# Final output scaling: part of the first token half moved to GpSimd, with its factor copied out of PSUM and the stores reordered

A Trainium2 kernel in raw Bass, reviewed for correctness before it was run.

## The reference

~~~python
import jax, jax.numpy as jnp
from jax import lax
import numpy as np
D_MODEL = 2048
BATCH = 1
SEQ = 256
DEPTH = 1
DEC_BATCH = 1
DEC_SEQ = 64
PAST_LEN = 128
CHUNK = 64
WINDOW = 128
WIN_CHUNKS = WINDOW // CHUNK
HEAD_DIM = 64
ATTN_WIDTH = D_MODEL // 2
N_Q_HEADS = ATTN_WIDTH // HEAD_DIM
N_KV_HEADS = N_Q_HEADS // 4
GQA_GROUP = N_Q_HEADS // N_KV_HEADS
KV_WIDTH = N_KV_HEADS * HEAD_DIM
POOL_WINDOWS = (2, 4, 8, 16)
N_POOL_GROUPS = len(POOL_WINDOWS)
POOL_WIDTH = D_MODEL - ATTN_WIDTH
POOL_GROUP_WIDTH = POOL_WIDTH // N_POOL_GROUPS
POOL_HIST = max(POOL_WINDOWS) - 1
D_FF = 4 * D_MODEL
PLE_DIM = 256
IN_WIDTH = ATTN_WIDTH + 2 * KV_WIDTH + POOL_WIDTH + 2 * D_MODEL
NORM_EPS = 1e-6
MASK_VALUE = -1e30
kernel_name = "chunk_causal_swa_sink_pool_hybrid_step"
def rmsnorm(x, g):
    xf = x.astype(jnp.float32)
    xf = xf * lax.rsqrt(jnp.mean(xf * xf, axis=-1, keepdims=True) + NORM_EPS)
    return (xf * g.astype(jnp.float32)).astype(x.dtype)
def alibi_slopes():
    h = np.arange(1, N_Q_HEADS + 1, dtype=np.float32)
    slopes = np.power(np.float32(2.0), -8.0 * h / N_Q_HEADS).astype(np.float32)
    return jnp.asarray(slopes).reshape(N_KV_HEADS, GQA_GROUP)
def block_attn(q, k, v, q_pos, k_pos, sinks):
    s = jnp.einsum('bnqkgd,bnskd->bnkgqs', q, k).astype(jnp.float32) * (HEAD_DIM ** -0.5)
    dist = jnp.abs(q_pos[:, :, None] - k_pos[:, None, :]).astype(jnp.float32)
    s = s - alibi_slopes()[None, None, :, :, None, None] * dist[None, :, None, None]
    qc = q_pos // CHUNK
    kc = k_pos // CHUNK
    valid = ((k_pos[:, None, :] >= 0)
             & (kc[:, None, :] <= qc[:, :, None])
             & (kc[:, None, :] > qc[:, :, None] - WIN_CHUNKS))
    s = jnp.where(valid[None, :, None, None], s, MASK_VALUE)
    sink = jnp.broadcast_to(sinks.astype(jnp.float32).reshape(N_KV_HEADS, GQA_GROUP)[None, None, :, :, None, None],
                            s.shape[:-1] + (1,))
    probs = jax.nn.softmax(jnp.concatenate([s, sink], axis=-1), axis=-1)[..., :-1]
    return jnp.einsum('bnkgqs,bnskd->bnqkgd', probs.astype(v.dtype), v)
def window_attention(q, k, v, hist_k, hist_v, sinks):
    bsz, L = q.shape[0], q.shape[1]
    if hist_k is None:
        nc = L // CHUNK
        qb = q.reshape(bsz, nc, CHUNK, N_KV_HEADS, GQA_GROUP, HEAD_DIM)
        kc = k.reshape(bsz, nc, CHUNK, N_KV_HEADS, HEAD_DIM)
        vc = v.reshape(bsz, nc, CHUNK, N_KV_HEADS, HEAD_DIM)
        pad = jnp.zeros_like(kc[:, :1])
        kb = jnp.concatenate([jnp.concatenate([pad, kc[:, :-1]], axis=1), kc], axis=2)
        vb = jnp.concatenate([jnp.concatenate([pad, vc[:, :-1]], axis=1), vc], axis=2)
        q_pos = jnp.arange(L, dtype=jnp.int32).reshape(nc, CHUNK)
        k_pos = jnp.concatenate([q_pos - CHUNK, q_pos], axis=1)
        new_k, new_v = k[:, -WINDOW:], v[:, -WINDOW:]
    else:
        qb = q.reshape(bsz, 1, L, N_KV_HEADS, GQA_GROUP, HEAD_DIM)
        k_all = jnp.concatenate([hist_k, k], axis=1)
        v_all = jnp.concatenate([hist_v, v], axis=1)
        kb, vb = k_all[:, None], v_all[:, None]
        q_pos = (PAST_LEN + jnp.arange(L, dtype=jnp.int32))[None]
        k_pos = jnp.concatenate([PAST_LEN - WINDOW + jnp.arange(WINDOW, dtype=jnp.int32),
                                 q_pos[0]])[None]
        new_k, new_v = k_all[:, -WINDOW:], v_all[:, -WINDOW:]
    out = block_attn(qb, kb, vb, q_pos, k_pos, sinks)
    return out.reshape(bsz, L, ATTN_WIDTH), new_k, new_v
def pool_mix(u, hist, pos0):
    L = u.shape[1]
    xp = jnp.concatenate([hist, u], axis=1).astype(jnp.float32)
    cs = jnp.concatenate([jnp.zeros_like(xp[:, :1]), jnp.cumsum(xp, axis=1)], axis=1)
    pos = pos0 + jnp.arange(L, dtype=jnp.int32)
    parts = []
    for g, w in enumerate(POOL_WINDOWS):
        sl = slice(g * POOL_GROUP_WIDTH, (g + 1) * POOL_GROUP_WIDTH)
        total = cs[:, POOL_HIST + 1:, sl] - cs[:, POOL_HIST + 1 - w:POOL_HIST + 1 - w + L, sl]
        cnt = jnp.minimum(w, pos + 1).astype(jnp.float32)
        parts.append(total / cnt[None, :, None])
    mean = jnp.concatenate(parts, axis=-1)
    return (mean - u.astype(jnp.float32)).astype(u.dtype)
def trunk_layer(h, p, hist_k, hist_v, hist_u, pos0, lw):
    bsz, L, _ = h.shape
    n1 = rmsnorm(h, lw['g_mix'])
    z = n1 @ lw['w_in']
    o = np.cumsum([0, ATTN_WIDTH, KV_WIDTH, KV_WIDTH, POOL_WIDTH, D_MODEL, D_MODEL])
    q = z[..., o[0]:o[1]].reshape(bsz, L, N_Q_HEADS, HEAD_DIM)
    k = z[..., o[1]:o[2]].reshape(bsz, L, N_KV_HEADS, HEAD_DIM)
    v = z[..., o[2]:o[3]].reshape(bsz, L, N_KV_HEADS, HEAD_DIM)
    u = z[..., o[3]:o[4]]
    g_a = z[..., o[4]:o[5]]
    g_b = z[..., o[5]:o[6]]
    a, new_k, new_v = window_attention(q, k, v, hist_k, hist_v, lw['sinks'])
    a = a @ lw['w_branch_a']
    if hist_u is None:
        hist_u = jnp.zeros((bsz, POOL_HIST, POOL_WIDTH), u.dtype)
        new_u = u[:, -POOL_HIST:]
    else:
        new_u = jnp.concatenate([hist_u, u], axis=1)[:, -POOL_HIST:]
    d = pool_mix(u, hist_u, pos0).reshape(bsz, L, N_POOL_GROUPS, POOL_GROUP_WIDTH)
    d = jnp.einsum('blgc,gce->blge', d, lw['pool_group_w']).reshape(bsz, L, POOL_WIDTH)
    b = (d * lw['pool_scale']) @ lw['w_branch_b']
    m = jax.nn.sigmoid(g_a) * a + jax.nn.sigmoid(g_b) * b
    h = h + m @ lw['w_out']
    hid = rmsnorm(h, lw['g_mlp']) @ lw['w_up']
    h = h + jnp.square(jax.nn.relu(hid)) @ lw['w_down']
    gate = jax.nn.sigmoid(rmsnorm(h, lw['g_ple']) @ lw['w_ple_gate'])
    e = rmsnorm((p @ lw['w_ple_proj']).astype(h.dtype), lw['g_ple_post'])
    h = h + gate * e
    return h, new_k, new_v, new_u
def setup_inputs(seed: int = 0) -> dict:
    key = jax.random.key(seed)
    ks = jax.random.split(key, 24)
    nrm = lambda k, shape, s=1.0: (jax.random.normal(k, shape, jnp.float32) * s)
    gain = lambda k, shape: 1.0 + 0.1 * jax.random.normal(k, shape, jnp.float32)
    return {
        'x_prompt': nrm(ks[0], (BATCH, SEQ, D_MODEL)),
        'x_sample': nrm(ks[1], (DEC_BATCH, DEC_SEQ, D_MODEL)),
        'cache_k': nrm(ks[2], (DEPTH, DEC_BATCH, WINDOW, N_KV_HEADS, HEAD_DIM)),
        'cache_v': nrm(ks[3], (DEPTH, DEC_BATCH, WINDOW, N_KV_HEADS, HEAD_DIM)),
        'state_pool': nrm(ks[4], (DEPTH, DEC_BATCH, POOL_HIST, POOL_WIDTH)),
        'p_prompt': nrm(ks[5], (DEPTH, BATCH, SEQ, PLE_DIM)),
        'p_sample': nrm(ks[6], (DEPTH, DEC_BATCH, DEC_SEQ, PLE_DIM)),
        'g_mix': gain(ks[7], (DEPTH, D_MODEL)),
        'w_in': nrm(ks[8], (DEPTH, D_MODEL, IN_WIDTH), D_MODEL ** -0.5),
        'attn_sinks': nrm(ks[9], (DEPTH, N_Q_HEADS), 0.5),
        'w_branch_a': nrm(ks[10], (DEPTH, ATTN_WIDTH, D_MODEL), ATTN_WIDTH ** -0.5),
        'pool_group_w': nrm(ks[11], (DEPTH, N_POOL_GROUPS, POOL_GROUP_WIDTH, POOL_GROUP_WIDTH), POOL_GROUP_WIDTH ** -0.5),
        'pool_scale': gain(ks[12], (DEPTH, POOL_WIDTH)),
        'w_branch_b': nrm(ks[13], (DEPTH, POOL_WIDTH, D_MODEL), POOL_WIDTH ** -0.5),
        'w_out': nrm(ks[14], (DEPTH, D_MODEL, D_MODEL), D_MODEL ** -0.5),
        'g_mlp': gain(ks[15], (DEPTH, D_MODEL)),
        'w_up': nrm(ks[16], (DEPTH, D_MODEL, D_FF), D_MODEL ** -0.5),
        'w_down': nrm(ks[17], (DEPTH, D_FF, D_MODEL), D_FF ** -0.5),
        'g_ple': gain(ks[18], (DEPTH, D_MODEL)),
        'w_ple_gate': nrm(ks[19], (DEPTH, D_MODEL, D_MODEL), D_MODEL ** -0.5),
        'w_ple_proj': nrm(ks[20], (DEPTH, PLE_DIM, D_MODEL), PLE_DIM ** -0.5),
        'g_ple_post': gain(ks[21], (DEPTH, D_MODEL)),
        'g_final': gain(ks[22], (D_MODEL,)),
    }
def reference(x_prompt, x_sample, cache_k, cache_v, state_pool, p_prompt, p_sample,
              g_mix, w_in, attn_sinks, w_branch_a, pool_group_w, pool_scale, w_branch_b,
              w_out, g_mlp, w_up, w_down, g_ple, w_ple_gate, w_ple_proj, g_ple_post, g_final):
    hp, hs = x_prompt, x_sample
    kp_l, vp_l, up_l, ksl, vsl, usl = [], [], [], [], [], []
    for i in range(DEPTH):
        lw = {'g_mix': g_mix[i], 'w_in': w_in[i], 'sinks': attn_sinks[i],
              'w_branch_a': w_branch_a[i], 'pool_group_w': pool_group_w[i],
              'pool_scale': pool_scale[i], 'w_branch_b': w_branch_b[i], 'w_out': w_out[i],
              'g_mlp': g_mlp[i], 'w_up': w_up[i], 'w_down': w_down[i], 'g_ple': g_ple[i],
              'w_ple_gate': w_ple_gate[i], 'w_ple_proj': w_ple_proj[i], 'g_ple_post': g_ple_post[i]}
        hp, kp, vp, up = trunk_layer(hp, p_prompt[i], None, None, None, 0, lw)
        hs, kk, vv, uu = trunk_layer(hs, p_sample[i], cache_k[i], cache_v[i], state_pool[i], PAST_LEN, lw)
        kp_l.append(kp); vp_l.append(vp); up_l.append(up)
        ksl.append(kk); vsl.append(vv); usl.append(uu)
    y_prompt = rmsnorm(hp, g_final)
    y_sample = rmsnorm(hs, g_final)
    new_k_prompt = jnp.stack(kp_l, 0)
    new_v_prompt = jnp.stack(vp_l, 0)
    new_pool_prompt = jnp.stack(up_l, 0)
    new_k_sample = jnp.stack(ksl, 0)
    new_v_sample = jnp.stack(vsl, 0)
    new_pool_sample = jnp.stack(usl, 0)
    return (y_prompt, y_sample, new_k_prompt, new_v_prompt, new_pool_prompt,
            new_k_sample, new_v_sample, new_pool_sample)
_drawn_inputs = setup_inputs
def setup_inputs(seed=0):
    import zlib
    import numpy as np
    out = dict(_drawn_inputs(seed))
    spreads = {}
    factors = {'attn_sinks': 8.0, 'g_ple': 4.642}
    for name, (base, spread) in spreads.items():
        noise = np.random.default_rng([zlib.crc32(name.encode()), seed]).standard_normal(out[name].shape)
        drawn = base * np.exp(spread * noise) if base else spread * noise
        out[name] = __import__('jax').numpy.asarray(drawn.astype(out[name].dtype))
    for name, factor in factors.items():
        out[name] = (out[name] * factor).astype(out[name].dtype)
    return out
~~~

## The kernel before

This version passed the check below.

Parts that the change does not touch are left out, as marked.

~~~python
from contextlib import ExitStack, contextmanager
import concourse.bass as bass
from concourse import mybir
ALU = mybir.AluOpType
ACT = mybir.ActivationFunctionType
AX = mybir.AxisListType
F32 = mybir.dt.float32
F32R = mybir.dt.float32r
P = 128
D = 2048
SEQ, DEC = 256, 64
T = DEC + SEQ
CHUNK = 64
HD = 64
NH, NKV = 16, 4
FF = 4 * D
PLE = 256
POOL_W = (16, 8, 4, 2)
HIST = max(POOL_W) - 1
EPS = 1e-6
MASK = -1e30
KD = D // P
KA = KD // 2
KP = PLE // P
NPAIR = NKV * HD // P
QPP = KA // NPAIR
FB = 4
KF = FF // P // FB
TILES = 16
UNIT = TILES * P
HALF = UNIT // 2
RAW = 4
SPLIT = 4
BANKS = 4
AHEAD = 2
SPLIT_AFTER = 4
U_FIRST = 0
U_KV = U_FIRST + 1
U_Q = U_KV + 2 * NPAIR
U_U = U_Q + KA
U_POOL = U_U + KA
U_MIX = U_POOL + 1
MIX = 6
U_OUT = U_MIX + KA * MIX
U_P0 = U_OUT + KD
U_MLP = U_P0 + 1
U_LAST = U_MLP + (FB - 1) * 2 * KF
U_GATE = U_LAST + 2 * KF
UNITS = U_GATE + KD
C_U = U_U - U_KV
C_POOL = C_U + KA
C_MIX = C_POOL + KA
C_OUT = C_MIX + KA * 8
C_P0 = C_OUT + KD
C_MLP = C_P0 + KD // 2
C_LAST = C_MLP + (FB - 1) * 2 * KF
C_GATE = C_LAST + 2 * KF
assert RAW == 4 and not any(c % BANKS for c in (C_U, C_POOL, C_MIX, C_OUT, C_P0, C_MLP, C_LAST, C_GATE))
STORED_FIRST = U_LAST - 1
def stored(u):
    return STORED_FIRST if u == U_FIRST else u - 1 if u < U_LAST else u
KX = 3 * CHUNK + SEQ
NB = T // CHUNK
KEYS = 2 * CHUNK
def window(b):
    return 0 if b == 0 else CHUNK * (b + 1)
PL = 2 * HIST + T
PL_S, PL_P = HIST, 2 * HIST + DEC
GROUPS = [(b, p) for p in range(NPAIR) for b in range(NB)]
NG = len(GROUPS)
STEPS = NG + 3
PAIR = QPP * CHUNK
assert PAIR == QPP // 2 * KEYS and NG % 2 == 0
U_STEP = U_Q + QPP
assert U_STEP + STEPS - 1 == U_POOL
DOUBLINGS = [POOL_W[c * P * len(POOL_W) // (KA * P)].bit_length() - 1 for c in range(KA)]
C_OWN = KA // 2
DOUBLED = [sum(DOUBLINGS[:c + 1]) for c in range(KA)]
@contextmanager
def fours(eng, first, end):
    with eng.Fori(0, (end - first) // 4, 1) as k:
        yield k * 4 + first
PARTS = ((0, T // 2), (T // 2, T))
LASTS = (KD - 2, KD - 1)
NLAST = len(LASTS)
TP = T // 2
NB_LAST = 2
X_PARTS = 8
HALVED = 3
WARM = 8
FIRST_PIECES = (0, HALF // 2, HALF)
SUM_AT = 12
Y_PIECES = ((0, 1), (1, 2), *((c, c + 2) for c in range(2, KD, 2)))
SUM_IN_LAST = 6
def small_ready(eng, used, full, u, n, o):
    if o % 4 == 3:
        eng.wait_ge(used, 2 * u + o // 4 + 1)
    else:
        eng.wait_ge(full, 6 * n + 3 * (o // 4) + o % 4 + 1)
def encoder_step(nc, x, cache_k, cache_v, hist, p_in, weights, gains, post_scale, sinks, alibi,
                 inv_count, ident_in, y, kv_prompt, kv_sample, pool_out):
    ctx = ExitStack()
    with ctx:
        def sb(name, cols, dt=F32, on=ctx):
            return on.enter_context(nc.sbuf_tensor(name, [P, cols], dt))
        def psum(name):
            return ctx.enter_context(nc.psum_tensor(name, [P, 512], F32))
        def sem(name):
            return ctx.enter_context(nc.semaphore(name))
        raw = sb("raw", RAW * UNIT)
        w_hi = sb("w_hi", SPLIT * HALF, F32R)
        w_lo = sb("w_lo", SPLIT * HALF, F32R)
        xa = sb("xa", 2 * KD * T, F32R)
        xa_hi, xa_lo = xa[:, 0:KD * T], xa[:, KD * T:2 * KD * T]
        xa_both = xa[:, :].rearrange("p (s c t) -> p s c t", s=2, c=KD)
        h = sb("h", KD * T)
        kx = h[:, KA * T:KA * T + NPAIR * KX]
        vx = h[:, KA * T + NPAIR * KX:KA * T + 2 * NPAIR * KX]
        with ExitStack() as first:
# ... lines 120 to 160 left out
        G_MIX, G_MLP, G_PLE, G_POST, G_FIN = range(5)
# ... lines 162 to 179 left out
        sm_ps = ctx.enter_context(nc.psum_tensor("sm_ps", [P, 2 * 512], F32))
# ... lines 181 to 184 left out
        spill = nc.dram_tensor("e_spill", (P, KA * T), F32, kind="Internal").ap()
# ... lines 186 to 232 left out
        at_t, at_tc = sem("at_t"), sem("at_tc")
        at_o = sem("at_o")
        at_h, at_l = sem("at_h"), sem("at_l")
        ms = sem("ms")
        mv = sem("mv")
        ml = sem("ml")
        fh, fl = sem("fh"), sem("fl")
        fs, fa = sem("fs"), sem("fa")
        hc = sem("hc")
        zero = sem("zero")
        eh, el = sem("eh"), sem("el")
        e_s, e_add = sem("e_s"), sem("e_add")
        uh, ul = sem("uh"), sem("ul")
        gs = sem("gs")
        gv = sem("gv")
        last_sq = sem("last_sq")
        spread = sem("spread")
        yv = sem("yv")
        half_set, last_root = sem("half_set"), sem("last_root")
        part_pre, part_gate = sem("part_pre"), sem("part_gate")
        part_mul, part_sum = sem("part_mul"), sem("part_sum")
        part_sq, part_add = sem("part_sq"), sem("part_add")
        part_out, part_low_in = sem("part_out"), sem("part_low_in")
        y_out_b = sem("y_out_b")
        CONSTS = 16 * (8 + 4 * NPAIR)
        block = ctx.enter_context(nc.Block())
        def y_part(t, part, c, end):
            a, z = PARTS[part]
            return t[:, :].rearrange("p (c t) -> p c t", c=KD)[:, c:end, a:z]
        @block.sync
        def _(sp):
            def load(u, stored_at, slot):
                nc.sync.dma_start(raw[:, slot * UNIT:(slot + 1) * UNIT],
                                  weights[bass.ds(stored_at * P, P), :]).then_inc(raw_in[slot], 16)
            def load_part(u, a, z, done):
                at = stored(u) * P
                nc.sync.dma_start(raw[:, u * UNIT + a:u * UNIT + z], weights[at:at + P, a:z]).then_inc(done, 16)
            def load_x(i):
                n = KD * T // X_PARTS
                nc.sync.dma_start(h[:, i * n:(i + 1) * n], x[:, i * n:(i + 1) * n]).then_inc(x_in[i], 16)
            for a, z, done in zip(FIRST_PIECES, (*FIRST_PIECES[1:], UNIT), (quarter_in, first_in[0], raw_in[0])):
                load_part(U_FIRST, a, z, done)
            load_x(0)
            load_x(1)
            load_part(1, 0, HALF, first_in[1])
            for i in range(2, 5):
                load_x(i)
            load_part(1, HALF, UNIT, raw_in[1])
            for i in range(5, X_PARTS):
# ... lines 282 to 296 left out
            for n in range(4):
                side, odd = divmod(n, 2)
                to, of = (slice(h * CHUNK, (h + 1) * CHUNK) for h in (odd, side))
                nc.sync.dma_start(sink_in[to, side * KA:(side + 1) * KA], sinks[of, :]).then_inc(const_in, 16)
            sp.wait_ge(used, 2)
            load(RAW, stored(RAW), 0)
            for u in range(RAW + 1, 2 * RAW):
                sp.wait_ge(lo_done, 2 * (u - RAW))
                load(u, stored(u), u % RAW)
            sp.wait_ge(ev_dve, KA // 2)
            sp.wait_ge(ev_act, KA // 2)
            nc.sync.dma_start(spill, e_first[:, :]).then_inc(spilled, 16)
            tail_at = U_LAST - (U_LAST - RAW) % RAW
            with fours(sp, 2 * RAW, tail_at) as u:
                for s in range(RAW):
                    sp.wait_ge(lo_done, 2 * u + (2 * s - 2 * RAW))
                    load(u + s, u + (s - 1), s)
            for u in range(tail_at, U_LAST):
                sp.wait_ge(lo_done, 2 * (u - RAW))
                load(u, stored(u), u % RAW)
            with fours(sp, U_LAST, UNITS) as u:
                for s in range(RAW):
                    sp.wait_ge(lo_done, 2 * u + (2 * s - 2 * RAW))
                    load(u + s, u + s, (U_LAST + s) % RAW)
            def store(part, i, done):
                c, end = Y_PIECES[i]
                sp.wait_ge(yv, part * len(Y_PIECES) + i + 1)
                nc.sync.dma_start(y_part(y, part, c, end), y_part(h, part, c, end)).then_inc(done, 16)
            for i in range(len(Y_PIECES)):
                store(0, i, y_out)
            for i in range(1, len(Y_PIECES), 2):
                store(1, i, y_out)
            sp.wait_ge(y_out, 16 * (len(Y_PIECES) + len(Y_PIECES) // 2))
        @block.gpsimd
        def _(pool):
            nc.gpsimd.memset(odd_sum, 0.0).then_inc(xodd, 1)
            for n in range(KD // 2):
                pool.wait_ge(xs, 2 * n + 2)
                pool.wait_ge(xodd, n + 1)
                nc.gpsimd.tensor_tensor(odd_sum, odd_sum, x_square(2 * n + 1), ALU.add).then_inc(xodd, 1)
            pool.wait_ge(xodd, KD // 2 + 1)
            def embedding_square(n, src, square):
                if n:
                    pool.wait_ge(e_add, n)
                nc.gpsimd.tensor_tensor(square[:, :], src, src, ALU.mult).then_inc(e_s, 1)
                pool.wait_ge(e_s, n + 1)
                nc.gpsimd.tensor_tensor(esum[:, :], esum[:, :], square[:, :], ALU.add).then_inc(e_add, 1)
            pool.wait_ge(ml, 2)
            pool.wait_ge(taken, U_Q - U_KV)
            for c in range(KA):
                if c % 2:
                    pool.wait_ge(ev_act, c // 2 + 1)
                else:
                    pool.wait_ge(ev_dve, c // 2 + 1)
                embedding_square(c, e_first[:, tt(c)], e_sq_first)
            pool.wait_ge(const_in, CONSTS)
            for n in range(4):
                if n:
                    pool.wait_ge(sink_done, n)
                side, odd = divmod(n, 2)
                rows = slice(odd * CHUNK, (odd + 1) * CHUNK)
# ... lines 358 to 361 left out
            def probabilities(g):
                pool.wait_ge(at_r, g + 1)
                pg = prob[:, (g % 3) * QPP * KEYS:(g % 3 + 1) * QPP * KEYS].rearrange("p (c k) -> p c k", c=QPP)
                of = rec[:, g * QPP:(g + 1) * QPP].unsqueeze(2).broadcast_to([P, QPP, KEYS])
                nc.gpsimd.tensor_tensor(pg, pg, of, ALU.mult).then_inc(at_p, 1)
            pool.wait_ge(sink_done, 4)
            for g in range(U_U - U_STEP - 1):
                probabilities(g)
            n = 0
            for c in range(KA):
# ... lines 372 to 374 left out
                    continue
                src = pline[:, (c % 2) * PL:(c % 2 + 1) * PL]
                pool.wait_ge(line_a, c + 1)
                pool.wait_ge(taken, C_U + c + 1)
                for k in range(DOUBLINGS[c]):
                    s = 1 << k
                    if k == 0 and c >= 2:
                        pool.wait_ge(p_d, 2 * c - 2)
                    if k == 1 and c:
                        pool.wait_ge(p_d, 2 * c)
                    dst = pacc[:, (n % 2) * PL:(n % 2 + 1) * PL]
                    if n:
                        pool.wait_ge(dbl, n)
                    nc.gpsimd.tensor_tensor(dst[:, 2 * s - 1:PL], src[:, 2 * s - 1:PL], src[:, s - 1:PL - s],
                                            ALU.add).then_inc(dbl, 1)
                    n += 1
                    src = dst
                    if k == min(2, DOUBLINGS[c]) - 1 and U_U - U_STEP - 1 + c < NG:
                        probabilities(U_U - U_STEP - 1 + c)
            for c in range(KA):
                pool.wait_ge(taken, C_P0 + c + 1)
                embedding_square(KA + c, e[:, tt(c)], e_sq)
            nc.gpsimd.memset(minus_half[:, :], -0.5).then_inc(half_set, 1)
            pool.wait_ge(half_set, 1)
            for part in range(2):
                cols = slice(part * NB_LAST, (part + 1) * NB_LAST)
                pool.wait_ge(n_var, 5 + part)
                nc.gpsimd.tensor_tensor(last_r[:, cols], last_var[:, cols], minus_half[:, cols],
                                        ALU.pow).then_inc(last_root, 1)
        @block.tensor
        def _(pe):
            def unit(u, parity, chunk, bank, depth, x_hi, x_lo, moving=None, ready=None, inner=False, spare={}):
                for t in range(TILES):
                    o, k = divmod(t, depth)
                    half = t // 8
                    if t % 8 == 0:
                        pe.wait_ge(lo_done, 2 * u + (half - 1))
                    if k == 0 and o not in spare and not (isinstance(chunk, int) and chunk + o < BANKS):
                        pe.wait_ge(taken, chunk + (o - BANKS + 1))
                    if ready:
                        ready(o, k)
                    at = (2 * parity + half) * HALF + (t % 8) * P
                    out = spare.get(o, acc[(bank + o) % BANKS])[:, 0:T]
                    m = moving(o, k) if moving else k
                    nc.tensor.matmul(out, w_hi[:, at:at + P], x_hi[:, m * T:(m + 1) * T], start=k == 0, stop=False)
                    nc.tensor.matmul(out, w_hi[:, at:at + P], x_lo[:, m * T:(m + 1) * T], start=False, stop=False)
                    mm = nc.tensor.matmul(out, w_lo[:, at:at + P], x_hi[:, m * T:(m + 1) * T],
                                          start=False, stop=k == depth - 1)
                    if t % 8 == 7:
                        mm.then_inc(used, 1)
                    elif inner and k == depth - 1:
                        mm.then_inc(full, 1)
            def partition_sum(n, *sources):
                if n >= 2:
# ... lines 429 to 500 left out
            for u in range(U_KV, U_STEP):
                unit(u, u % 2, u - U_KV, (u - U_KV) % BANKS, KD, xa_hi, xa_lo,
                     ready=(lambda o, k: pe.wait_ge(xl, k + 1)) if u == U_KV else None)
                if u == U_KV + 2:
                    pe.wait_ge(ev_act, KA // 2)
# ... lines 506 to 533 left out
            with fours(pe, U_OUT, U_P0) as u:
                for s in range(4):
                    unit(u + s, (U_OUT + s) % 2, u + (s + C_OUT - U_OUT), s, KD, xb_hi, xb_lo,
                         ready=(lambda o, k: pe.wait_ge(ml, 2 + k + 1)) if s == 0 else None)
            def embed(u, chunk):
                unit(u, u % 2, chunk, 0, KP, p_hi, p_lo, moving=lambda o, k: k,
# ... lines 540 to 542 left out
            def up_down(u0, c0, n, at, between=None):
                with fours(pe, 0, KF) as i:
                    for s in range(4):
                        unit(i + u0 + s, (at + s) % 2, i + c0 + s, s, KD, xa_hi, xa_lo,
                             ready=(lambda o, k: pe.wait_ge(fl, k + 1)) if s == 0 else None)
                if between:
                    between()
                with fours(pe, 0, KF) as i:
                    for s in range(4):
                        unit(i + u0 + (KF + s), (at + s) % 2, i + c0 + (KF + s), s, KF, xb_hi, xb_lo,
                             ready=(lambda o, k: pe.wait_ge(ul, n + (2 + k + 1))) if s == 0 else None)
            with pe.Fori(0, FB - 1, 1) as b:
                up_down(b * (2 * KF) + U_MLP, b * (2 * KF) + C_MLP, b * KF, U_MLP)
# ... lines 556 to 560 left out
            for s in range(4):
                gate(U_GATE, s, (lambda o, k: pe.wait_ge(fl, KD + k + 1)) if s == 0 else None)
                if s == 0:
                    split_sum(3)
# ... lines 565 to 628 left out
        def _(act):
# ... lines 630 to 681 left out
            for c in range(KD):
                if c >= 4:
                    act.wait_ge(*((xodd, c // 2) if c % 2 else (xadd, c // 2 - 1)))
                nc.scalar.activation(x_square(c), h[:, tt(c)], ACT.Square).then_inc(xs, 1)
                if c == SPLIT_AFTER:
# ... lines 687 to 703 left out
            for n, bank in enumerate((s_ps, t_ps, o_ps)):
                act.wait_ge(v_tr, n + 1)
                m = min(4, NB * NPAIR - 4 * n) * P
                nc.scalar.activation(vt[:, 4 * n * P:4 * n * P + m], bank[:, 0:m], ACT.Copy).then_inc(v_copy, 1)
            def moves(i):
                if i % 2 == 0 and 0 <= i - 4 < NG:
                    act.wait_ge(at_o, i // 2 - 1)
                    for g in (i - 4, i - 3):
# ... lines 712 to 714 left out
                        src = o_ps[:, g % 2 * PAIR:(g % 2 + 1) * PAIR].rearrange("p (c t) -> p c t", c=QPP)
                        nc.scalar.activation(dst, src, ACT.Copy).then_inc(at_h, 1)
                if 0 <= i - 2 < NG:
                    g = i - 2
# ... lines 719 to 721 left out
                    nc.scalar.activation(prob_t[:, (g % 2) * QPP * P:(g % 2 + 1) * QPP * P], t_ps[:, :],
                                         ACT.Copy).then_inc(at_tc, 1)
            def exponents(i):
                if i < NG:
# ... lines 726 to 734 left out
            def pool_high(c):
                act.wait_ge(p_d, 2 * c + 2)
                nc.scalar.activation(d_hi[:, tt(c)], duo(tv, c % 2), ACT.Copy).then_inc(ph, 1)
            def history(c):
                line = pline[:, (c % 2) * PL:(c % 2 + 1) * PL]
                if c >= 2:
                    act.wait_ge(p_d, 2 * (c - 1))
                nc.scalar.activation(line[:, 0:HIST], hst[:, c * HIST:(c + 1) * HIST], ACT.Copy).then_inc(line_a, 1)
            act.wait_ge(const_in, CONSTS)
            ahead(U_STEP, U_STEP, [0])
# ... lines 745 to 797 left out
            def finish(n, c, g, high, parity):
                square(n, parity)
                nc.scalar.activation(high[:, tt(c)], duo(tv, parity), ACT.Copy, scale=gain(g, c)).then_inc(fh, 1)
                nc.scalar.activation(h[:, tt(c)], duo(tv, parity), ACT.Copy).then_inc(hc, 1)
            def square(n, parity):
                act.wait_ge(fa, n + 1)
                nc.scalar.activation(duo(sq, parity), duo(tv, parity), ACT.Square).then_inc(fs, 1)
            def out_chunks(first, end):
                with fours(act, first, end) as i:
                    for s in range(4):
# ... lines 808 to 812 left out
            for k in range(KP):
                nc.scalar.activation(p_hi[:, tt(k)], p_raw[:, tt(k)], ACT.Copy).then_inc(eh, 1)
            out_chunks(KD - 4, KD)
            part_high(1, sumsq, fa, 2 + KD)
            ahead(U_P0, U_P0)
            root(1, sumsq, r)
            def up(u0, c0, n, at, first=0, end=KF):
                with fours(act, first, end) as i:
                    for s in range(4):
# ... lines 822 to 835 left out
            act.wait_ge(ul, 2 + FB * KF)
            def last_down(first, end):
                with fours(act, first, end) as i:
                    for s in range(4):
# ... lines 840 to 848 left out
            def gate(n, parity):
# ... lines 850 to 852 left out
                square(n + 2 * KD, parity)
                nc.scalar.activation(h[:, tt(n)], duo(tv, parity), ACT.Copy, scale=gain(G_FIN, n)).then_inc(hc, 1)
            for c in range(4):
                if c:
# ... lines 857 to 861 left out
                    gate(i + s, s % 2)
            for c in range(KD - 4, LASTS[0]):
                ahead(U_GATE + c, U_GATE + c)
                gate(c, c % 2)
            def part_gated(n, c, part):
                act.wait_ge(part_pre, n + 1)
                nc.scalar.activation(half(tv, c % 2, part), half(tv, c % 2, part), ACT.Sigmoid).then_inc(part_gate, 1)
                act.wait_ge(part_sum, n + 1)
                if n == 2 * NLAST - 1:
                    nc.scalar.activation(half(sq, c % 2, part), half(tv, c % 2, part), ACT.Square).then_inc(last_sq, 1)
                elif c != LASTS[-1]:
                    nc.scalar.activation(half(sq, c % 2, part), half(tv, c % 2, part), ACT.Square).then_inc(part_sq, 1)
                nc.scalar.activation(half(h, c, part), half(tv, c % 2, part), ACT.Copy,
                                     scale=gain(G_FIN, c)).then_inc(part_out, 1)
            def mean_square(part, bank):
                act.wait_ge(n_mm, 5 + part)
                nc.scalar.activation(last_var[:, part * NB_LAST:(part + 1) * NB_LAST], bank[:, 0:NB_LAST], ACT.Copy,
                                     bias=EPS, scale=1.0 / D).then_inc(n_var, 1)
            act.wait_ge(fa, 2 + 2 * KD + LASTS[0])
            n = 0
            for part, bank in enumerate((m_ps, t_ps)):
                for c in LASTS:
                    part_gated(n, c, part)
                    n += 1
                mean_square(part, bank)
            for i in range(0, len(Y_PIECES), 2):
                c, end = Y_PIECES[i]
                act.wait_ge(yv, len(Y_PIECES) + i + 1)
                nc.scalar.dma_start(y_part(y, 1, c, end), y_part(h, 1, c, end)).then_inc(y_out_b, 16)
            act.wait_ge(y_out_b, 16 * (len(Y_PIECES) // 2 + 1))
        @block.vector
        def _(dve):
            def split(u, at, halves=range(2)):
                for half in halves:
                    dve.wait_ge(hi_done, 2 * u + (half - 1))
                    dst = (2 * (at % 2) + half) * HALF
                    src = (at % RAW) * UNIT + half * HALF
                    nc.vector.tensor_tensor(w_lo[:, dst:dst + HALF], raw[:, src:src + HALF],
                                            w_hi[:, dst:dst + HALF], ALU.subtract).then_inc(lo_done, 1)
            def ahead(u, at, halves=range(2)):
                split(u + AHEAD, at + AHEAD, halves)
            def factor(n, var, out, cols=T):
                inverse_root(n, var, out, cols)
                newton(n, var, out, cols)
            def inverse_root(n, var, out, cols=T):
                dve.wait_ge(n_mm, n + 1)
                nc.vector.tensor_scalar(var[:, 0:cols], sums[n % 2][:, 0:cols], 1.0 / D, EPS,
                                        ALU.mult, ALU.add).then_inc(n_var, 1)
                dve.wait_ge(n_std, n + 1)
                nc.vector.reciprocal(out[:, 0:cols], out[:, 0:cols]).then_inc(n_r, 1)
            def newton(n, var, out, cols=T):
                v, f = var[:, 0:cols], out[:, 0:cols]
                dve.wait_ge(n_r, 4 * n + 1)
                nc.vector.tensor_tensor(v, v, f, ALU.mult).then_inc(n_r, 1)
                dve.wait_ge(n_r, 4 * n + 2)
                nc.vector.scalar_tensor_tensor(out=v, in0=v, scalar=-0.5, in1=f,
                                               op0=ALU.mult, op1=ALU.mult).then_inc(n_r, 1)
                dve.wait_ge(n_r, 4 * n + 3)
                nc.vector.scalar_tensor_tensor(out=f, in0=v, scalar=1.5, in1=f,
                                               op0=ALU.add, op1=ALU.mult).then_inc(n_r, 1)
                dve.wait_ge(n_r, 4 * n + 4)
            def part_low(n, of):
# ... lines 924 to 942 left out
            def low(c):
                dve.wait_ge(xh, c + 1)
                nc.vector.scalar_tensor_tensor(out=xa_lo[:, tt(c)], in0=h[:, tt(c)], scalar=gain(G_MIX, c),
                                               in1=xa_hi[:, tt(c)], op0=ALU.mult, op1=ALU.subtract).then_inc(xl, 1)
            evict_first(0)
            evict_first(2)
# ... lines 949 to 974 left out
            for n, line in enumerate((kx, vx)):
                for p in range(NPAIR):
# ... lines 977 to 980 left out
                    nc.vector.tensor_tensor(line[:, at + 3 * CHUNK:at + KX], acc[u][:, DEC:T], r[:, DEC:T],
                                            ALU.mult).then_inc(taken, 1)
                    if u == 0:
                        ahead(U_KV + 2, U_KV + 2, [1])
# ... lines 985 to 998 left out
            def queries(u):
                dve.wait_ge(used, 2 * u + 2)
                two, odd = divmod(u - U_Q, 2)
                nc.vector.tensor_tensor(
                    q[:, two * 2 * T:(two + 1) * 2 * T].rearrange("p (b o t) -> p b o t", b=NB, o=2)[:, :, odd, :],
                    acc[(u - U_KV) % BANKS][:, 0:T].rearrange("p (b t) -> p b t", b=NB),
                    r[:, :].rearrange("p (b t) -> p b t", b=NB), ALU.mult).then_inc(taken, 1)
                ahead(u, u, [0])
                denominators(u - U_STEP - 1)
# ... lines 1008 to 1010 left out
            def step(i):
# ... lines 1012 to 1020 left out
                if i < NG:
# ... lines 1022 to 1028 left out
                    nc.vector.scalar_tensor_tensor(
# ... lines 1030 to 1032 left out
                        in1=bias[:, p * QPP * KEYS:(p + 1) * QPP * KEYS].rearrange("p (s k) -> p s k", s=2),
                        op0=ALU.mult, op1=ALU.add).then_inc(at_s, 1)
                    dve.wait_ge(at_s, i + 1)
                    if b == 1:
# ... lines 1037 to 1042 left out
            def pool_mean(c):
# ... lines 1044 to 1056 left out
                nc.vector.tensor_tensor(pfix[:, :], sums[:, PL_P:PL_P + HIST], icnt[:, g * HIST:(g + 1) * HIST],
                                        ALU.mult).then_inc(p_d, 1)
                dve.wait_ge(p_d, 2 * c + 1)
                nc.vector.tensor_tensor(out[:, DEC:DEC + HIST], pfix[:, :], line[:, PL_P:PL_P + HIST],
# ... lines 1061 to 1082 left out
            for u in range(U_U, U_POOL):
# ... lines 1084 to 1089 left out
                nc.vector.tensor_tensor(line[:, PL_S:PL_S + DEC], ps[:, 0:DEC], r[:, 0:DEC], ALU.mult)
                nc.vector.tensor_tensor(line[:, PL_P:PL], ps[:, DEC:T], r[:, DEC:T], ALU.mult).then_inc(taken, 1)
                if 0 < c <= C_OWN:
                    pool_mean(c - 1)
# ... lines 1094 to 1119 left out
            with dve.Fori(0, KA // 2, 1) as jj:
                for g in range(2):
# ... lines 1122 to 1125 left out
                    for s in range(4):
                        dve.wait_ge(used, 2 * u + (2 * s + 2))
                        nc.vector.tensor_tensor(sg[:, tt(s)], acc[s][:, 0:T], r[:, :], ALU.mult).then_inc(taken, 1)
                        ahead(u + s, at + s)
                    for s in range(2):
                        dve.wait_ge(used, 2 * u + (2 * 4 + s + 1))
                        dve.wait_ge(ms, j * 4 + (s + 1))
                        nc.vector.tensor_tensor(sg[:, tt(s)], acc[s][:, 0:T], sg[:, tt(s)], ALU.mult).then_inc(taken, 1)
                    ahead(u + 4, at + 4)
                    for s in range(2):
                        dve.wait_ge(used, 2 * u + (2 * 5 + s + 1))
                        dve.wait_ge(ms, j * 4 + (2 + s + 1))
                        nc.vector.tensor_tensor(sg[:, tt(2 + s)], acc[2 + s][:, 0:T], sg[:, tt(2 + s)],
                                                ALU.mult).then_inc(taken, 1)
                        dve.wait_ge(taken, c0 + (6 + s + 1))
                        m = bass.ds((j * 2 + s) * T, T)
# ... lines 1142 to 1148 left out
            def finish(n, c, g, high, low, parity):
                dve.wait_ge(fh, n + 1)
                nc.vector.scalar_tensor_tensor(out=low[:, tt(c)], in0=duo(tv, parity), scalar=gain(g, c),
                                               in1=high[:, tt(c)], op0=ALU.mult, op1=ALU.subtract).then_inc(fl, 1)
                add_square(n, parity)
            def add_square(n, parity):
# ... lines 1155 to 1158 left out
            dve.wait_ge(h_in, 16)
            def out_chunks(first, end):
                with fours(dve, first, end) as i:
                    for s in range(4):
# ... lines 1163 to 1184 left out
            clear_sum(1)
            def up(u0, c0, n, at, first=0, end=KF):
                with fours(dve, first, end) as i:
                    for s in range(4):
                        dve.wait_ge(used, 2 * i + 2 * u0 + (2 * s + 2))
                        nc.vector.scalar_tensor_tensor(out=duo(tv, s % 2), in0=acc[s][:, 0:T], scalar=0.0,
                                                       in1=r[:, :], op0=ALU.max, op1=ALU.mult).then_inc(taken, 1)
                        ahead(i + u0 + s, at + s)
                        dve.wait_ge(uh, i + n + (s + 1))
# ... lines 1194 to 1205 left out
            up(U_LAST, C_LAST, (FB - 1) * KF, U_LAST, SUM_AT, KF)
            def last_down(first, end):
                with fours(dve, first, end) as i:
                    for s in range(4):
# ... lines 1210 to 1223 left out
            def ple_chunk(n, bank, between=None):
                parity = bank % 2
                dve.wait_ge(hc, n + (2 * KD + 1))
                dve.wait_ge(used, 2 * n + (2 * U_GATE + 2))
                nc.vector.tensor_tensor(duo(tv, parity), acc[bank][:, 0:T], r[:, :], ALU.mult).then_inc(taken, 1)
                if between:
                    between()
                nc.vector.scalar_tensor_tensor(out=ple[:, :], in0=e[:, tt(n)], scalar=gain(G_POST, n), in1=re[:, :],
                                               op0=ALU.mult, op1=ALU.mult).then_inc(gv, 1)
                dve.wait_ge(gv, 3 * n + 1)
                dve.wait_ge(gs, n + 1)
                nc.vector.tensor_tensor(ple[:, :], ple[:, :], duo(tv, parity), ALU.mult).then_inc(gv, 1)
                dve.wait_ge(gv, 3 * n + 2)
                nc.vector.tensor_tensor(duo(tv, parity), h[:, tt(n)], ple[:, :], ALU.add).then_inc(gv, 1)
# ... lines 1238 to 1246 left out
            for i, c in enumerate(LASTS):
                nc.vector.scalar_tensor_tensor(out=sg[:, tt(i)], in0=e[:, tt(c)], scalar=gain(G_POST, c), in1=re[:, :],
                                               op0=ALU.mult, op1=ALU.mult).then_inc(gv, 1)
            def order(c, part):
                return part * NLAST + LASTS.index(c)
            def part_evict(c, part, between=None):
# ... lines 1253 to 1263 left out
                if part == 1:
# ... lines 1265 to 1267 left out
                    dve.wait_ge(part_low_in, LASTS.index(c) + 1)
                nc.vector.tensor_tensor(to, to, r[:, a:z], ALU.mult).then_inc(part_pre, 1)
            def part_product(c, part):
                n = order(c, part)
                dve.wait_ge(gv, 3 * LASTS[0] + LASTS.index(c) + 1)
                dve.wait_ge(part_gate, n + 1)
                own = half(sg, LASTS.index(c), part)
                nc.vector.tensor_tensor(own, own, half(tv, c % 2, part), ALU.mult).then_inc(part_mul, 1)
            def part_chunk(c, part):
                n = order(c, part)
# ... lines 1278 to 1280 left out
            def part_square(part):
                n = order(LASTS[-1], part)
                of = half(tv, LASTS[-1] % 2, part)
                dve.wait_ge(part_sum, n + 1)
                nc.vector.tensor_tensor(half(sq, LASTS[-1] % 2, part), of, of, ALU.mult).then_inc(last_sq, 1)
            def part_total(c, part):
                if c == LASTS[-1]:
                    dve.wait_ge(last_sq, part + 1)
                    dve.wait_ge(part_add, part * NLAST + NLAST - 1)
                else:
                    dve.wait_ge(part_sq, part * (NLAST - 1) + LASTS.index(c) + 1)
                    dve.wait_ge(fa, 2 + 2 * KD + LASTS[0])
                own = half(sumsq, 0, part)
                nc.vector.tensor_tensor(own, own, half(sq, c % 2, part), ALU.add).then_inc(part_add, 1)
            def scaled(part, bank, i):
                c, end = Y_PIECES[i]
                if end > LASTS[0]:
                    dve.wait_ge(part_out, (part + 1) * NLAST)
                if i == 0:
                    dve.wait_ge(hc, 2 * KD + LASTS[0] + 2)
                    dve.wait_ge(spread, part + 1)
                by = bank[:, 0:TP].unsqueeze(1).broadcast_to([P, end - c, TP])
                nc.vector.tensor_tensor(y_part(h, part, c, end), y_part(h, part, c, end), by, ALU.mult).then_inc(yv, 1)
            first, last = LASTS
            part_evict(first, 0)
            part_product(first, 0)
            part_chunk(first, 0)
            part_total(first, 0)
            part_evict(last, 0)
            part_product(last, 0)
            part_chunk(last, 0)
            part_square(0)
            part_total(last, 0)
            part_evict(first, 1)
            part_product(first, 1)
            part_chunk(first, 1)
            part_evict(last, 1, lambda i: scaled(0, s_ps, i))
            part_total(first, 1)
            part_product(last, 1)
            scaled(0, s_ps, 2)
            part_chunk(last, 1)
            for i in range(3, len(Y_PIECES)):
                scaled(0, s_ps, i)
            for i in range(len(Y_PIECES)):
                scaled(1, o_ps, i)
def _tiles(w, np):
    i, o = w.shape
    return w.reshape(i // P, P, o // P, P).transpose(2, 1, 0, 3)
def _units(w, np):
    t = _tiles(w, np)
    per = TILES // t.shape[2]
    n = t.shape[0] // per
    return t.reshape(n, per, P, t.shape[2], P).transpose(0, 2, 1, 3, 4).reshape(n, P, UNIT)
def kernel(**inputs):
    import numpy as np
    import concourse.bacc as bacc
    from concourse.bass_utils import run_bass_kernel_spmd
    a = {k: np.asarray(v) for k, v in inputs.items()}
    heads = [8 * p + 4 * s + c for p in range(NPAIR) for c in range(QPP) for s in range(2)]
    qcols = np.concatenate([np.arange(hd * HD, (hd + 1) * HD) for hd in heads])
    width = KA * P // len(POOL_W)
    pcols = np.arange(KA * P).reshape(len(POOL_W), width)[::-1].ravel()
    w_in = a["w_in"][0]
    o = np.cumsum([0, NH * HD, NKV * HD, NKV * HD, KA * P, D, D])
    part = [w_in[:, o[n]:o[n + 1]] for n in range(6)]
    ga, gb = _units(part[4], np), _units(part[5], np)
# ... lines 1347 to 1393 left out
    for name, v in arrays.items():
        v = np.ascontiguousarray(v)
        sent[f"in_{name}"] = v
        args[name] = nc.dram_tensor(f"in_{name}", v.shape, mybir.dt.from_np(v.dtype), kind="ExternalInput").ap()
    for name, shape in outs.items():
        args[name] = nc.dram_tensor(f"out_{name}", shape, F32, kind="ExternalOutput").ap()
# ... lines 1400 to 1411 left out
~~~

## The change

The last stage multiplies the normalised rows by the final root factor and stores them in two token halves. The change takes three of the nine first-half pieces away from VectorE and gives them to GpSimd, so that VectorE reaches the second half sooner. GpSimd cannot read PSUM, so ScalarE first copies the spread factor from `s_ps` into the finished half of `r`. The stores wait on a new semaphore for those pieces, and SP issues them in an order that interleaves the two producers.

~~~diff
--- before.py
+++ after.py
@@ -91,8 +91,10 @@
 FIRST_PIECES = (0, HALF // 2, HALF)
 SUM_AT = 12
 Y_PIECES = ((0, 1), (1, 2), *((c, c + 2) for c in range(2, KD, 2)))
 SUM_IN_LAST = 6
+POOL_PIECES = (6, 7, 8)
+STORE_ORDER = (0, 1, 2, 6, 3, 4, 7, 5, 8)
 def small_ready(eng, used, full, u, n, o):
     if o % 4 == 3:
         eng.wait_ge(used, 2 * u + o // 4 + 1)
     else:
@@ -253,8 +255,9 @@
         part_mul, part_sum = sem("part_mul"), sem("part_sum")
         part_sq, part_add = sem("part_sq"), sem("part_add")
         part_out, part_low_in = sem("part_out"), sem("part_low_in")
         y_out_b = sem("y_out_b")
+        r_copied, y_pool = sem("r_copied"), sem("y_pool")
         CONSTS = 16 * (8 + 4 * NPAIR)
         block = ctx.enter_context(nc.Block())
         def y_part(t, part, c, end):
             a, z = PARTS[part]
@@ -319,11 +322,16 @@
                     sp.wait_ge(lo_done, 2 * u + (2 * s - 2 * RAW))
                     load(u + s, u + s, (U_LAST + s) % RAW)
             def store(part, i, done):
                 c, end = Y_PIECES[i]
-                sp.wait_ge(yv, part * len(Y_PIECES) + i + 1)
+                if part:
+                    sp.wait_ge(yv, POOL_PIECES[0] + i + 1)
+                elif i in POOL_PIECES:
+                    sp.wait_ge(y_pool, i - POOL_PIECES[0] + 1)
+                else:
+                    sp.wait_ge(yv, i + 1)
                 nc.sync.dma_start(y_part(y, part, c, end), y_part(h, part, c, end)).then_inc(done, 16)
-            for i in range(len(Y_PIECES)):
+            for i in STORE_ORDER:
                 store(0, i, y_out)
             for i in range(1, len(Y_PIECES), 2):
                 store(1, i, y_out)
             sp.wait_ge(y_out, 16 * (len(Y_PIECES) + len(Y_PIECES) // 2))
@@ -395,13 +403,21 @@
                 pool.wait_ge(taken, C_P0 + c + 1)
                 embedding_square(KA + c, e[:, tt(c)], e_sq)
             nc.gpsimd.memset(minus_half[:, :], -0.5).then_inc(half_set, 1)
             pool.wait_ge(half_set, 1)
-            for part in range(2):
+            def root_of(part):
                 cols = slice(part * NB_LAST, (part + 1) * NB_LAST)
                 pool.wait_ge(n_var, 5 + part)
                 nc.gpsimd.tensor_tensor(last_r[:, cols], last_var[:, cols], minus_half[:, cols],
                                         ALU.pow).then_inc(last_root, 1)
+            root_of(0)
+            pool.wait_ge(r_copied, 1)
+            pool.wait_ge(part_out, NLAST)
+            for i in POOL_PIECES:
+                c, end = Y_PIECES[i]
+                by = r[:, 0:TP].unsqueeze(1).broadcast_to([P, end - c, TP])
+                nc.gpsimd.tensor_tensor(y_part(h, 0, c, end), y_part(h, 0, c, end), by, ALU.mult).then_inc(y_pool, 1)
+            root_of(1)
         @block.tensor
         def _(pe):
             def unit(u, parity, chunk, bank, depth, x_hi, x_lo, moving=None, ready=None, inner=False, spare={}):
                 for t in range(TILES):
@@ -882,12 +898,15 @@
             for part, bank in enumerate((m_ps, t_ps)):
                 for c in LASTS:
                     part_gated(n, c, part)
                     n += 1
+                    if n == NLAST + 1:
+                        act.wait_ge(spread, 1)
+                        nc.scalar.activation(r[:, 0:TP], s_ps[:, 0:TP], ACT.Copy).then_inc(r_copied, 1)
                 mean_square(part, bank)
             for i in range(0, len(Y_PIECES), 2):
                 c, end = Y_PIECES[i]
-                act.wait_ge(yv, len(Y_PIECES) + i + 1)
+                act.wait_ge(yv, POOL_PIECES[0] + i + 1)
                 nc.scalar.dma_start(y_part(y, 1, c, end), y_part(h, 1, c, end)).then_inc(y_out_b, 16)
             act.wait_ge(y_out_b, 16 * (len(Y_PIECES) // 2 + 1))
         @block.vector
         def _(dve):
@@ -1318,9 +1337,9 @@
             part_total(first, 1)
             part_product(last, 1)
             scaled(0, s_ps, 2)
             part_chunk(last, 1)
-            for i in range(3, len(Y_PIECES)):
+            for i in range(3, POOL_PIECES[0]):
                 scaled(0, s_ps, i)
             for i in range(len(Y_PIECES)):
                 scaled(1, o_ps, i)
 def _tiles(w, np):
~~~

## The check

The check is the build for the chip, then a run in the instruction-level simulator with its race detector on. The run must end, and the outputs must be finite and agree with the reference within bounds. The ways it can end:

A. it passes
B. a data race: two accesses to the same memory (SBUF, PSUM or DRAM) that nothing orders, a PSUM bank conflict among them
C. a semaphore race: a wait that different increments can meet, or an increment or clear that is not ordered with a wait and can change what the wait sees
D. deadlock or hang: instructions wait on each other for ever, whether the build finds the cycle, the simulator stops, or the run times out
E. NaN or inf turns up in an output or on the way
F. wrong values: finite, but they differ from the reference by more than the check allows
G. a read of memory that was never written or still holds another tile's data, or an access out of bounds
H. the build refuses the kernel: no space, an operand or instruction that the hardware rules do not allow, or a check of the builder such as low-precision accumulation
I. the chip stops the program with an error

## The review, before the run

**Counts.** `Y_PIECES` has nine entries. VectorE now scales first-half pieces 0 to 5, so `yv` runs 1 to 6, then second-half pieces 0 to 8, so `yv` runs 7 to 15. The second-half waits on SP and ScalarE are `POOL_PIECES[0] + i + 1`, which is 7 to 15 and matches. GpSimd's `y_pool` runs 1 to 3, and `i - POOL_PIECES[0] + 1` gives 1, 2, 3 for pieces 6, 7, 8. `STORE_ORDER` is a permutation of 0 to 8. SP issues 9 + 4 stores and waits for 16·13. ScalarE issues 5 and waits for 16·5. Each new semaphore has one producing engine. Safe.

**Overwriting `r[:, 0:TP]`.** The latest earlier readers are the first-half evictions, `nc.vector.tensor_tensor(to, to, r[:, a:z], ALU.mult).then_inc(part_pre, 1)`. VectorE's order is first/0, last/0, first/1, so `part_pre` = 3 comes after both of those reads. ScalarE copies when `n == NLAST + 1`, that is after `part_gated(2, …)`, which waited for `part_pre` 3. The remaining eviction, last/1, reads the other 160 columns, taking `a, z` as `PARTS[part]`. Safe.

**GpSimd reading `r` and `h`.** `r` is ordered by `pool.wait_ge(r_copied, 1)`. Chunks 14 and 15 are ordered by `part_out` ≥ 2. GpSimd has no `hc` wait for chunks 10 to 13, but ScalarE wrote them in `gate` before the instruction that increments `r_copied`. The kernel already relies on a later increment covering an earlier instruction of the same engine: the first of the two `line` writes in the `U_U` loop carries no increment. Safe.

**Interleaved regions of `h`.** GpSimd writes tokens 0 to 159 of chunks 10 to 15. ScalarE's late writes and VectorE's second-half scaling touch tokens 160 to 319. `scaled(1, …)` also waits for `spread` 2, which needs `root_of(1)`, issued after the GpSimd products. The stores of pieces 6 to 8 wait for `y_pool`. Safe.

**Deadlock.** ScalarE now waits for `spread` 1 before `part_gated(3)`. That spread needs `root_of(0)`, which needs `n_var` 5 from `mean_square(0)`, already issued. The old VectorE stream waited for the same spread inside `part_evict(last, 1, …)`, before it released `part_pre` 4, so the spread cannot depend on later ScalarE gating. GpSimd waits for `r_copied` and `part_out` 2, both produced before the `n_var` 6 that `root_of(1)` needs. No cycle.

**Shapes and numerics.** `by` is `[P, 2, 160]` with a zero step in the middle, in fp32, and GpSimd already runs broadcast products in `probabilities`. The ScalarE `Copy` from fp32 PSUM to fp32 SBUF keeps the factor that VectorE uses. GpSimd touches no PSUM.

**Least trusted place: the bank of `s_ps`.** ScalarE reads `s_ps[:, 0:TP]` while VectorE reads the same bank in `scaled(0, s_ps, i)` for pieces 0 to 5. Both wait only for `spread` 1, and neither waits for the other. ScalarE gets there two short activations after `part_sum` 3, and VectorE's first scaling follows `part_chunk(first, 1)`, so they can overlap. The Trainium skill's PSUM page says that a ScalarE read against a VectorE read of one bank and quadrant raises a collision on silicon.

The only writer of that bank in this stage is the PE spread, and both readers are ordered after it. No bytes change under either read, so an ordinary hazard check that needs a write on one side has nothing to report. A checker that counts read against read per bank would refuse it. No line of code closes this, so it carries nearly all the remaining risk.

Chances: A 56%, B 36%, C 1%, D 2%, E 1%, F 2%, G 1%, H 1%, I 0%.

Forecast: A

## The result

The version failed with a data race.

~~~text
PsumBankConflict: PSUM bank conflict (core 0): Activation READ(sm_ps) and the earlier DVE READ(sm_ps) both use PSUM bank 4, partitions 0-31, and nothing orders them: the earlier instruction is DVE instruction #1175 and engine Activation is only synchronized with DVE instructions through #1173. Two engines may not access one 2048-byte PSUM bank within the same 32-partition quadrant at the same time, reads included and whether or not their bytes overlap (here partitions 0-127 on DVE and 0-127 on Activation): the bank is one single-ported RAM per partition and the hardware does not arbitrate. On trn2 the NEFF runs to completion and NRT reports TRAINIUM_NC_ERROR_TYPE_PSUM_COLLISION (NRT_EXEC_COMPLETED_WITH_ERR, code 1004), a colliding read can return corrupted data and a colliding Activation or DVE write is mostly dropped; measured for every pairing of a PE write, an Activation read or write and a DVE read or write in one block, clean across quadrants and across banks. Order the two with a semaphore wait, or put them on different banks. (neuron-cc's scheduler fences such pairs, in a pass concourse does not run; Tile serializes the accesses to each PSUM bank.)
Prior Instruction I-8623 : DVE TensorTensor wait:S[spread]>=1 out=[dt.float32@h_set:[[5120, 128], [1, 160]]] in=[dt.float32@h_set:[[5120, 128], [1, 160]], dt.float32@sm_ps_set:[[1024, 128], [1, 160]]] op=AluOpType.mult  update:S[yv]++1
Current Instruction I-6405 : ACT Activation wait:S[spread]>=1 out=[dt.float32@r_set:[[320, 128], [1, 160]]] in=[dt.float32@sm_ps_set:[[1024, 128], [1, 160]], 0, 1, 0] func=ActivationFunctionType.Copy  update:S[r_copied]++1
~~~

## The repair

A later version passed the same check. Against the failing version:

~~~diff
--- before.py
+++ after.py
@@ -893,21 +893,18 @@
                 act.wait_ge(n_mm, 5 + part)
                 nc.scalar.activation(last_var[:, part * NB_LAST:(part + 1) * NB_LAST], bank[:, 0:NB_LAST], ACT.Copy,
                                      bias=EPS, scale=1.0 / D).then_inc(n_var, 1)
             act.wait_ge(fa, 2 + 2 * KD + LASTS[0])
             n = 0
             for part, bank in enumerate((m_ps, t_ps)):
                 for c in LASTS:
                     part_gated(n, c, part)
                     n += 1
-                    if n == NLAST + 1:
-                        act.wait_ge(spread, 1)
-                        nc.scalar.activation(r[:, 0:TP], s_ps[:, 0:TP], ACT.Copy).then_inc(r_copied, 1)
                 mean_square(part, bank)
             for i in range(0, len(Y_PIECES), 2):
                 c, end = Y_PIECES[i]
                 act.wait_ge(yv, POOL_PIECES[0] + i + 1)
                 nc.scalar.dma_start(y_part(y, 1, c, end), y_part(h, 1, c, end)).then_inc(y_out_b, 16)
             act.wait_ge(y_out_b, 16 * (len(Y_PIECES) // 2 + 1))
         @block.vector
         def _(dve):
             def split(u, at, halves=range(2)):
@@ -1312,19 +1309,22 @@
                 own = half(sumsq, 0, part)
                 nc.vector.tensor_tensor(own, own, half(sq, c % 2, part), ALU.add).then_inc(part_add, 1)
             def scaled(part, bank, i):
                 c, end = Y_PIECES[i]
                 if end > LASTS[0]:
                     dve.wait_ge(part_out, (part + 1) * NLAST)
                 if i == 0:
                     dve.wait_ge(hc, 2 * KD + LASTS[0] + 2)
                     dve.wait_ge(spread, part + 1)
-                by = bank[:, 0:TP].unsqueeze(1).broadcast_to([P, end - c, TP])
+                    if part == 0:
+                        nc.vector.tensor_copy(r[:, 0:TP], bank[:, 0:TP]).then_inc(r_copied, 1)
+                        dve.wait_ge(r_copied, 1)
+                by = (bank if part else r)[:, 0:TP].unsqueeze(1).broadcast_to([P, end - c, TP])
                 nc.vector.tensor_tensor(y_part(h, part, c, end), y_part(h, part, c, end), by, ALU.mult).then_inc(yv, 1)
             first, last = LASTS
             part_evict(first, 0)
             part_product(first, 0)
             part_chunk(first, 0)
             part_total(first, 0)
             part_evict(last, 0)
             part_product(last, 0)
             part_chunk(last, 0)
~~~

## Which parts matter

Each of these was run through the same check:

- only the part of the repair at lines 902 to 904 (from `if n == NLAST + 1:`) of the failing version: deadlocked ("DeadlockException: Deadlock detected! / simulate(): machine quiescent with 22 timeline(s) still parked — deadlock: /   core 0 I-226: parked on SemWait { wait: SyncWait { sync_type: semaphore, id: 203, ant_name: Some("y_pool"), wait_mode: sem_ge_imm, wait_value: Some(1), wait_reg: None }, receive_overhead_ns: 0 }")
- only the part of the repair at lines 1321 to 1321 (from `by = bank[:, 0:TP].unsqueeze(1).broadcast_to([P, end - c, TP])`) of the failing version: failed with a data race, as before

## Why

**The fault.** After the change, two engines read the same PSUM bank with no wait between them. ScalarE reads it in the new line

`nc.scalar.activation(r[:, 0:TP], s_ps[:, 0:TP], ACT.Copy).then_inc(r_copied, 1)`

VectorE reads it in `scaled(0, s_ps, i)`, whose factor is `by = bank[:, 0:TP]...`. The tool names both as reads of `sm_ps` in bank 4. The definition of `s_ps` is left out, but the match shows that it lies in `sm_ps`.

**How the message arises.** The VectorE instruction in the report waits on `spread >= 1`, writes one run of 160 columns of `h` and increments `yv`. In `scaled`, only `i == 0` waits for `spread`, so this is the first-half product for piece 0. The ScalarE instruction also waits on `spread >= 1`.

That wait orders both readers after the PE's write and says nothing about each other. ScalarE's last visible wait on VectorE before the copy is `act.wait_ge(part_sum, n + 1)` with n = 2, that is `part_sum` 3, from `part_chunk(first, 1)`. VectorE issues `scaled(0, s_ps, 0)` after that, inside `part_evict(last, 1, ...)`. This agrees with "only synchronized with DVE instructions through #1173" against a read at #1175. The lines that would number these two exactly are left out.

In the other direction, VectorE has no wait on `r_copied` at all. By the visible code, piece 1, which the order of the calls puts in the same `part_evict(last, 1, ...)`, is equally unordered against the copy. Pieces 2 to 5 come after `part_product(last, 1)`, whose wait for `part_gate` 4 is met by a ScalarE instruction issued after the copy, so they are ordered behind it. The check stopped at its first report.

Before the change, ScalarE did not read `s_ps` after `spread`, so VectorE was the only reader there.

**The repair.** It deletes the ScalarE copy. VectorE makes the copy instead, behind its existing `spread` wait: `nc.vector.tensor_copy(r[:, 0:TP], bank[:, 0:TP]).then_inc(r_copied, 1)`. ScalarE then no longer touches the bank in this window, so the conflict is gone rather than hidden from the checker. GpSimd still gets its factor through `r_copied`.

The overwrite of `r` stays safe. VectorE's earlier first-half reads are proved complete by its wait for `part_gate` 3 before the copy, since that ScalarE instruction had waited for `part_pre` 3, and the pending eviction reads the other columns.

The repair also makes `by` read `r` for the first half. With that, `dve.wait_ge(r_copied, 1)` orders VectorE's own write of `r` before its reads.

**What the part runs decide.**
- Deleting the ScalarE copy alone deadlocks. Nothing increments `r_copied`, so GpSimd stays at `pool.wait_ge(r_copied, 1)` before its products. `y_pool` never rises, and SP is parked on `y_pool` >= 1. The deletion therefore needs the replacement copy.
- Making the replacement at line 1321 alone, which is the VectorE copy with its wait and the new `by`, still fails with a data race. Which pair it reports is not shown. By the visible code, the ScalarE copy that is kept and the VectorE copy would both read `s_ps` and both write `r[:, 0:TP]`, with no wait between the two.

**Not settled.** The inserted VectorE copy was not run without the new `by`. By the code, the deletion plus the copy with its increment would be enough, with `by` left reading `bank`, since VectorE would then be the bank's only reader in this window (not run). Another cure by the code is to keep the ScalarE copy and make VectorE wait for `r_copied` before its first `scaled(0, ...)` (not run).

## On a chip

The fault can do harm on a chip. The Trainium skill's page "PSUM — Partial Sum Buffer" reports that a ScalarE read overlapping a VectorE read of one bank and quadrant raised `PSUM_COLLISION` on every measured execute, and that colliding readers mostly get wrong data while the run ends with status 1004. Whether these two reads would meet in time on silicon is not shown, but nothing in the code keeps them apart.

## The review in hindsight

The review found the exact pair and the missing order: "Both wait only for `spread` 1, and neither waits for the other." It even stated that the two can overlap and that silicon treats read against read as a collision. It then chose A.

The step that went wrong is "No bytes change under either read, so an ordinary hazard check that needs a write on one side has nothing to report." That assumed the race detector compares bytes and needs a writer. The check's own case B lists "a PSUM bank conflict among them", and the page cited in the paragraph before it says that reads against reads are included. With those two facts, the sentence "No line of code closes this" already decided for B.

The code shows it before any run: ScalarE's copy and VectorE's `scaled(0, s_ps, i)` name the same bank, ScalarE's last visible wait on VectorE before the copy is `part_sum` 3, and VectorE has no wait on `r_copied`. The first visible VectorE wait that covers the copy is for `part_gate` 4, after pieces 0 and 1, so the review's "pieces 0 to 5" was too wide.

The accounts of `yv`, `y_pool` and the store order are not contradicted: those lines are unchanged in the repaired version, which passed.

## What to carry to other kernels

When a change gives a second engine a read of a PSUM bank, look for a wait between the two readers, not only between each reader and the writer. Two engines released by the same semaphore are, by that wait, ordered after its producer and not against each other. Treat PSUM hazards per bank and 32-partition quadrant, with reads against reads included. If the data must reach an engine that cannot read PSUM, let the engine already reading the bank make the copy, and carry over the increment that the consumer waits for: dropping the old copy alone deadlocked.
